# A change to a kernel

A Trainium2 kernel in raw Bass. Each change is traced through the code before it is run; then its result is given, and at the end why.

## The inputs

From the reference program:

~~~python
D_MODEL = 1024
BATCH = 1
SEQ = 512
DEPTH = 2
GRID_W = 64
CTX_LEN = 256
Q_BLOCK = 128
EPS = 1e-6
ROPE_BASE = 10000.0
H_A = 8
Q_LORA = 384
KV_LORA = 256
NOPE_A = 64
ROPE_A = 32
V_A = 64
H_B = 4
DH_B = 64
V_B = 2 * DH_B
D_FF = 2816
CONV_W = 3
QKV_B = H_B * 2 * DH_B
IN_W = Q_LORA + KV_LORA + ROPE_A + 3 * QKV_B + 2 * D_MODEL
A_HEADS = 8
HEAD_DIM = 64
A_WIDTH = A_HEADS * HEAD_DIM
IDX_HEADS = 4
IDX_DIM = 64
TOPK_MAX = 256
ATTN_SCALE = HEAD_DIM ** -0.5
IDX_SCALE = (IDX_DIM ** -0.5) * (IDX_HEADS ** -0.5)
ROPE_THETA = 500000.0
ROT_DIM = HEAD_DIM // 4
B_HEADS = 4
B_DK = 32
B_DV = 64
B_KWIDTH = B_HEADS * B_DK
B_VWIDTH = B_HEADS * B_DV
GATE_RANK = 16
GATE_TAU = 16.0
CHUNK = 64
POOL_WINDOWS = (2, 4, 8, 16)
C_GROUPS = 4
C_GROUP_DIM = 64
C_WIDTH = C_GROUPS * C_GROUP_DIM
MIX_WIDTH = A_WIDTH + B_VWIDTH + C_WIDTH
IN_WIDTH = sum(SPLIT_SIZES)
CONV_WIDTH = 3
_drawn_inputs = setup_inputs
def setup_inputs(seed=0):
    out = dict(first_inputs(seed))
    for name, value in second_inputs(seed + 1).items():
        if name != "x":
            out[name + "_2"] = value
    return out
def setup_inputs(seed=0):
    import zlib
    import numpy as np
    out = dict(_drawn_inputs(seed))
    spreads = {}
    factors = {'g_mix': 5.568,
     'g_ffn': 3.047,
     'g_q': 8.0,
     'g_kv': 8.0,
     'lam_q1': 4.593,
     'lam_k1': 4.801,
     'lam_q2': 4.577,
     'lam_k2': 5.167,
     'g_sub': 4.843,
     'conv_b': 4.653,
     'b_gate_2': 8.0,
     'gla_norm_g_2': 5.886,
     'norm2_g_2': 2.749,
     'conv_b_2': 6.677,
     'final_norm_g_2': 2.842}
    for name, (base, spread) in spreads.items():
        noise = np.random.default_rng([zlib.crc32(name.encode()), seed]).standard_normal(out[name].shape)
        drawn = base * np.exp(spread * noise) if base else spread * noise
        out[name] = __import__('jax').numpy.asarray(drawn.astype(out[name].dtype))
    for name, factor in factors.items():
        out[name] = (out[name] * factor).astype(out[name].dtype)
    return out
~~~

## The kernel

This version passes the check below. Parts that the changes do not touch are left out, as marked.

~~~python
import math
import numpy as np
import concourse.bass as bass
import concourse.mybir as mybir
from concourse.alu_op_type import AluOpType as ALU
P = 128
D = 1024
DC = D // P
CTX, SEQ = 256, 512
TOK = CTX + SEQ
LAYERS = 2
EPS = 1e-6
# ... lines 13 to 15 left out
H_B, DH_B = 4, 64
# ... lines 17 to 20 left out
MODS = 6 * DC
HEADS, HD = 8, 64
# ... lines 23 to 30 left out
HALVES = (256, 128, 64, 32, 16)
QT = SEQ // P
NORM_BANK = 7
TILE_COLS = P
SLAB_TILES = 8
SLAB = SLAB_TILES * TILE_COLS
RAW_SLOTS, SPLIT_SLOTS = 2, 2
# ... lines 38 to 47 left out
    at, n = {}, 0
# ... lines 49 to 58 left out
        at[name] = (n, width)
# ... lines 60 to 66 left out
HALF = FC // 2
BOTH_DOWN = HALF * DC // SLAB_TILES
# ... lines 69 to 75 left out
ADA_GROUPS = ([(0, m) for m in range(2 * DC)], [(0, m) for m in range(2 * DC, MODS)],
              [(1, m) for m in range(2 * DC, MODS)], [(1, m) for m in range(2 * DC)])
ADA_VECTORS = (2, 2, 1, 2)
ADA_SLOTS = (0, 2, 6, 8)
# ... lines 80 to 83 left out
ADA_AFTER = {**{n: 2 for n in range(2, 8)}, 8: 1, 9: 1, **{n: 2 for n in range(10, 15)}, 21: 5, 22: 3}
# ... lines 85 to 89 left out
    return sum(len(range(slot, len(tiles), slots)) for tiles, slots in zip(ADA_GROUPS[1:group], ADA_SLOTS[1:])
               if slot < slots)
class Count:
    def __init__(self, n=0):
        self.n, self.i, self.per = n, None, 0
    def add(self, k=1):
        self.n += k
        return self
    def now(self, back=0, times=1):
        v = (self.n - back) * times
        return v if self.i is None else self.i * (self.per * times) + v
    def enter(self, i, per):
        self.i, self.per, self.start = i, per, self.n
    def leave(self, turns):
        assert self.n == self.start + self.per, (self.n, self.start, self.per)
        self.i, self.n = None, self.start + self.per * turns
# ... lines 106 to 115 left out
        for c, _ in self.counts:
# ... lines 117 to 119 left out
BOTH = [(0, CTX), (CTX, SEQ)]
LAT = [(CTX, SEQ)]
def roped(tiles):
    events, pending = [], None
    for name, groups, rope in tiles:
        events += [("gemm", name, g) for g in groups]
        if pending is not None:
            events.append(("rot", pending, None))
        pending = name if rope else None
    if pending is not None:
        events.append(("rot", pending, None))
    return events
def tile_of(name, groups):
    return [("gemm", name, g) for g in groups]
def lora_events(l):
    G = groups_of(l)
    events = [e for m in range(3) for e in tile_of(("cq", m), G)]
# ... lines 137 to 143 left out
def up_events(l):
    G = groups_of(l)
    after = {("qr", 0): ("dq", 3), ("qr", 1): ("qr", 0), ("qn", 0): ("qr", 1)}
    events = []
# ... lines 148 to 160 left out
    for kind, name, g in units:
# ... lines 162 to 165 left out
    total, done, at = sum(w for w, _ in pieces), 0.0, 0
# ... lines 167 to 185 left out
    kind, m = name
    if kind in ("qr", "qn"):
# ... lines 188 to 191 left out
def plain(*names):
    return [("gemm", name, g) for name in names for g in LAT]
GATE_ROW, KEY_ROW = 32, 64
IN2_INDEX = (plain(("qi", 0), ("qi", 1), "kgw") + [("rot", ("qi", 0), None), ("rot", ("qi", 1), None)]
# ... lines 196 to 203 stand in the diff
          for l in range(LAYERS)]
POOL_SLABS = [range(n + 5, n + 20) for n in IN2_AT]
# ... lines 206 to 210 left out
def build(nc, wstream, ada_w, c_in, params, x_in, rope_tab, pos_in, cnt_in, ada_first, c_cols, out):
    from contextlib import ExitStack
    ctx = ExitStack()
    with ctx:
# ... lines 215 to 240 left out
        def ph(name, kb, shape, dt=F32):
            return sb(name, shape, dt, at=PH + int(kb * KB))
# ... lines 243 to 254 left out
        SEQS = (TOK, SEQ)
# ... lines 256 to 269 left out
        rot = [[ph(f"rot{l}{i}", a + 2 * i, [P, SEQ]) for i in range(2)] for l, a in enumerate((127, 135))]
# ... lines 271 to 293 left out
        h2 = ph("h2", 0, [P, 2, DC, SEQ], F32R)
# ... lines 295 to 307 left out
        qa = ph("qa", 32, [P, 4, SEQ])
        ka = ph("ka", 40, [P, 4, SEQ])
        va = ph("va", 48, [P, QT, 512])
# ... lines 311 to 315 left out
        rb = ph("rb", 70, [P, 2, SEQ])
# ... lines 317 to 325 left out
        cos2 = ph("cos2", 81, [P, SEQ])
        sin2 = ph("sin2", 83, [P, SEQ])
# ... lines 328 to 335 left out
        att_diag = [ph(f"att_diag{i}", a, [P, SEQ]) for i, a in enumerate((97, 125, 141, 127))]
        tmp = [ph(f"tmp{i}", 130 + 2 * i, [P, SEQ]) for i in range(4)]
        pos = ph("pos", 126, [P, SEQ], I32)
        win = [ph(f"win{i}", 138 + 4.125 * i, [P, 2, PAD + SEQ]) for i in range(2)]
        cnt = ph("cnt", 122, [P, 2, SEQ])
# ... lines 341 to 353 stand in the diff
            return par[rows, a + j:a + j + w]
        def banks(b, n):
            return ps[:, b:b + 2, :].rearrange("p b n -> p (b n)")[:, 0:n]
# ... lines 357 to 359 left out
        raw_ready = [sem(f"raw_ready{i}") for i in range(RAW_SLOTS)]
        hi_split = sem("hi_split")
        split_done = sem("split_done")
        slab_used = sem("slab_used")
# ... lines 364 to 367 left out
        ada_ready = [sem(f"ada_ready{i}") for i in range(max(ADA_SLOTS))]
# ... lines 369 to 375 left out
        acc_taken = sem("acc_taken")
# ... lines 377 to 383 left out
        full_ready = sem("full_ready")
        hi_ready = sem("hi_ready")
# ... lines 386 to 390 left out
        rot_done = sem("rot_done")
# ... lines 392 to 402 left out
        o_ready = sem("o_ready")
        o_taken = sem("o_taken")
# ... lines 405 to 431 left out
        def _(sp):
# ... lines 433 to 435 left out
            def reload(turn, s):
                sp.wait_ge(split_done, turn * RAW_SLOTS + (s + 1 - RAW_SLOTS))
# ... lines 438 to 442 left out
            def load_c(group):
                sp.wait_ge(ada_space, group)
                sp.dma_start(ada_c[group][:, :, :], c_in[:, 0:ADA_VECTORS[group], :]).then_inc(c_loaded, 16)
            def load_tile(group, n):
# ... lines 447 to 449 left out
                sp.dma_start(ada_t[group][n % slots][:, :], ada_w[first + n]).then_inc(ada_ready[n % slots], 16)
# ... lines 451 to 461 left out
            end = max(ADA_AFTER) + 3 + RAW_SLOTS - (max(ADA_AFTER) + 3) % RAW_SLOTS
# ... lines 463 to 470 left out
            for group, first in ((2, DOWN_AT[0]), (3, DOWN_AT[1])):
                load_turns(end // RAW_SLOTS, first // RAW_SLOTS)
                ahead, tiles, n = first + RAW_SLOTS, len(ADA_GROUPS[group]), 0
                end = -(-(ahead + BOTH_DOWN) // RAW_SLOTS) * RAW_SLOTS
                for g in range(first // RAW_SLOTS * RAW_SLOTS, end):
                    reload(g // RAW_SLOTS, g % RAW_SLOTS)
# ... lines 477 to 483 stand in the diff
                assert n == tiles
            load_turns(end // RAW_SLOTS, N_SLABS // RAW_SLOTS)
# ... lines 486 to 490 left out
        def _(pe):
            slab, res, sq, hl = Count(), Count(), Count(), Count()
            items, outs, norms, added = Count(), Count(), Count(), Count()
            def open_slab():
                slab.add()
                pe.wait_ge(split_done, slab.now())
                return split[:, (slab.n - 1) % SPLIT_SLOTS]
            owner = {}
            def open_acc(n, bank=None):
                res.add()
                if bank is not None:
                    if bank in owner:
                        pe.wait_ge(acc_taken, owner[bank])
                    owner[bank] = res.n
                    return ps[:, bank, 0:n]
                if res.n > ACC_BANKS or res.i is not None:
                    pe.wait_ge(acc_taken, res.now(back=ACC_BANKS))
                return ps[:, (res.n - 1) % ACC_BANKS, 0:n]
            def product(o, w, t, a, first, last):
                wh, wl = (w[:, j, t * P:(t + 1) * P] for j in range(2))
                nc.tensor.matmul(o, wh, a[0], start=first, stop=False)
                nc.tensor.matmul(o, wh, a[1], start=False, stop=False)
                return nc.tensor.matmul(o, wl, a[0], start=False, stop=last)
            def gemm(w, t0, K, act, g, closes, bank=None, signal=acc_ready):
                o = open_acc(g[1], bank)
                for k in range(K):
                    mm = product(o, w, t0 + k, act(k, g), k == 0, k == K - 1)
                if closes:
                    mm.then_inc(slab_used, 1)
                else:
                    mm.then_inc(signal, 1)
            def rotate(perm, src, after, bank=None):
                pe.wait_ge(acc_taken, after)
                o = open_acc(SEQ, bank)
                nc.tensor.matmul(o, col(perm, 0, P), src, start=True, stop=True).then_inc(acc_ready, 1)
            def norm(segs, sums, heads=1):
                tiles = norm_sums(segs, sums, heads)
                norm_spread(0, tiles, heads)
            def norm_sums(segs, sums, heads=1):
                norms.add()
                if norms.n > 1:
                    pe.wait_ge(var_ready, norms.now(back=1))
                weight = col("ones") if heads == 1 else col("headsum", 0, P)[:, 0:P:DV]
                tiles = [[c0 + t * P for c0, n in groups for t in range(n // P)] for _, groups in segs]
# ... lines 535 to 563 left out
            def own(t):
                return lambda k, g: (t[:, 0, k, 0:g[1]], t[:, 1, k, 0:g[1]])
# ... lines 566 to 661 left out
            def mla(l):
# ... lines 663 to 674 left out
                G = groups_of(l)
# ... lines 676 to 678 left out
                        placed["tiles"] = norm_sums([(3, own_tokens(l, G)), (2, BOTH)], sumL[l])
                    elif what == "spread":
                        norm_spread(0, placed["tiles"])
# ... lines 682 to 785 left out
                def fill(i, part):
                    for kind, name, g, k in fills[i][part]:
                        if kind == "rot":
                            rotate(perm(name), src(name), at[name], bank=NORM_BANK)
                            rots.add()
                            continue
                        if k == 0:
                            if name not in at:
                                at["w"] = open_slab()
                            at["o"] = open_acc(g[1], NORM_BANK)
                            at[name] = res.n
                        mm = product(at["o"], at["w"], k, cols(h_hl)(k, g), k == 0, k == DC - 1)
                        if k == DC - 1:
                            mm.then_inc(slab_used if closes_slab(name, g) else acc_ready, 1)
# ... lines 800 to 843 left out
            def wait_rot():
                pe.wait_ge(rot_done, rots.now())
# ... lines 846 to 860 left out
            def mixed(l):
                G = groups_of(l)
# ... lines 863 to 908 left out
            def chunk_norm(groups, sums, first=0):
                tiles = [(c0 - first) // P + t for c0, n in groups for t in range(n // P)]
# ... lines 911 to 961 left out
            def ffn_both():
                chunk_norm(BOTH, sumN[0])
                for half in range(2):
# ... lines 965 to 972 left out
                    for m in range(DC):
                        os = [open_acc(g[1]) for g in BOTH]
                        for k in range(HALF):
# ... lines 976 to 980 left out
                            for o, g in zip(os, BOTH):
                                mm = product(o, w, t % SLAB_TILES, wide(k, g), k == 0, k == HALF - 1)
                                if g == BOTH[-1] and t % SLAB_TILES == SLAB_TILES - 1:
                                    mm.then_inc(slab_used, 1)
# ... lines 985 to 990 left out
            def in2(l):
                src = {"qa": qa, "ka": ka, "qi": qi}
                def projections(events, at=None):
                    project(events, lambda name: (0, DC, True, True, LAT[-1]), lambda name: own(h2),
                            lambda name: "perm_2",
                            lambda name: ki[:, :] if name == "ki" else src[name[0]][:, name[1], :], layer=l, at=at)
# ... lines 997 to 1004 left out
            def index_logits(t, h):
# ... lines 1006 to 1008 left out
                pe.wait_ge(rot_done, rots.now() + INDEX_ROTS)
# ... lines 1010 to 1014 left out
            def gla(l):
                for c in range(2):
                    pe.wait_ge(pool_ready, l + 1)
                    o = open_acc(SEQ)
                    nc.tensor.matmul(o, col(f"w_pool{l}", c * P, P), tmp[c][:, :], start=True, stop=True).then_inc(acc_ready, 1)
                pe.wait_ge(acc_taken, res.now())
                pe.wait_ge(qk_ready, (l + 1) * 10)
                def products(p):
# ... lines 1023 to 1031 left out
                    for lev in (4, 2, 3):
                        half = HALVES[lev]
                        for j in range(QT):
                            for k0 in (0,) if lev != 3 else (0, 2 * half):
                                for h in heads:
                                    if lev == 4:
                                        mm = block_product(h, 2, j * P, lev, j * P, P, j * P, P)
                                    else:
# ... lines 1040 to 1051 stand in the diff
                        v = vb[:, j, h * DV:(h + 1) * DV]
                        mm = nc.tensor.matmul(o[:, j * P:(j + 1) * P], v, att_diag[h][:, j * P:(j + 1) * P],
                                              start=j == 0, stop=j == QT - 1)
                        if j < QT - 1:
                            at = (0, 4 * P, 3 * P)[j]
                            nc.tensor.matmul(o[:, (j + 1) * P:SEQ], v, att_off_t[h][:, at:at + (QT - 1 - j) * P],
# ... lines 1058 to 1069 stand in the diff
                        r = slice(HD * a, HD * a + HD)
                        mm = nc.tensor.matmul(ps[:, 2 * (i % 2) + a, 0:(t + 1) * P], qa[r, j, t * P:(t + 1) * P],
                                              ka[r, j, 0:(t + 1) * P], start=True, stop=True)
                    mm.then_inc(s_ready, 1)
                def turn_maps(i):
# ... lines 1075 to 1078 left out
                    for a in range(2):
                        for k in range(t + 1):
                            mm = nc.tensor.transpose(ps[:, 4 + a, k * P:(k + 1) * P], p2[i % 3][:, a, k * P:(k + 1) * P],
                                                     col("ident", 0, P))
                    mm.then_inc(t_ready, 1)
# ... lines 1084 to 1106 stand in the diff
                normed.add(n)
                exped.add(2 * n)
                outs.add(n)
                maps.add(2 * n)
            def mixed2(l):
                pe.wait_ge(o_taken, outs.now())
                tiles = norm_sums([(1, [(0, SEQ)])] * 2, sumG, heads=2)
# ... lines 1114 to 1135 left out
        def _(act):
            res, acc, slab, sq, full = Count(), Count(), Count(), Count(), Count()
            norms, squared, rots, items, outs = (Count() for _ in range(5))
            merges, steps, idx, spreads = (Count() for _ in range(4))
            cut = Count()
            copy = ACT.Copy
            def take(n, closes, bank=None):
                res.add()
                if closes:
                    slab.add()
                    act.wait_ge(slab_used, slab.now())
                else:
                    acc.add()
                    act.wait_ge(acc_ready, acc.now())
                return ps[:, (res.n - 1) % ACC_BANKS if bank is None else bank, 0:n]
            def bring(dst, src, func=copy, closes=False, **kw):
                nc.scalar.activation(dst, src, func, **kw).then_inc(acc_taken, 1)
                if closes:
                    split_high()
            def split_high():
# ... lines 1156 to 1159 left out
                act.wait_ge(raw_ready[n % RAW_SLOTS], n // RAW_SLOTS * 16 + 16)
                if n >= SPLIT_SLOTS:
                    act.wait_ge(slab_used, n - SPLIT_SLOTS + 1)
                nc.scalar.activation(split[:, n % SPLIT_SLOTS, 0, :], raw[:, n % RAW_SLOTS, :], copy).then_inc(hi_split, 1)
            def pass_slab():
                slab.add()
                act.wait_ge(slab_used, slab.now())
# ... lines 1167 to 1171 left out
            def squares(src, chunks, groups, first, ring):
                act.wait_ge(acc_taken, res.now())
                c = span(groups)
                for k in range(chunks):
                    dst = first
                    if k:
                        squared.add()
                        dst = ring[squared.n % 2]
                        if squared.n > 2:
                            act.wait_ge(sq_summed, squared.now(back=2))
                    nc.scalar.activation(dst[:, c], src(k), ACT.Square).then_inc(sq_ready, 1)
# ... lines 1183 to 1187 left out
            def square_part(m, g, sums, ring, first=0):
                res.add()
                act.wait_ge(acc_taken, res.now())
                dst = sums
                if m:
                    squared.add()
                    dst = ring[squared.n % 2]
# ... lines 1195 to 1197 left out
            def raise_chunk(m, gains, double=False):
# ... lines 1199 to 1203 left out
                for i in range(2 if double else 1):
                    dst = sumR[i]
                    if m:
                        squared.add()
                        dst = sqR[squared.n % 2]
# ... lines 1209 to 1230 left out
            def span(groups):
                return slice(groups[0][0], groups[-1][0] + groups[-1][1])
# ... lines 1233 to 1267 left out
            def mla(l):
                G = groups_of(l)
# ... lines 1270 to 1330 left out
                def fill(i, part):
                    for kind, name, g, k in fills[i][part]:
                        if k == DC - 1:
                            settle(l, kind, name, g, bank=NORM_BANK)
# ... lines 1335 to 1372 left out
            def mixed(l):
                G = groups_of(l)
# ... lines 1375 to 1474 left out
            def ffn_both(l):
# ... lines 1476 to 1478 left out
                def tile(m, j):
                    full.add()
                    convs.add()
                    act.wait_ge(full_ready, full.now(back=2))
# ... lines 1483 to 1488 left out
                    act.wait_ge(full_ready, full.now())
                    nc.scalar.activation(gw_hl[:, 0, m, :], cbw[:, :], copy).then_inc(hi_ready, 1)
                for half in range(2):
# ... lines 1492 to 1494 left out
                    for m in range(DC):
# ... lines 1496 to 1498 left out
                        if half == 0:
                            res.add(len(BOTH))
                            if m == DC - 1:
                                pass_slab()
                                act.wait_ge(acc_taken, res.now())
# ... lines 1504 to 1509 left out
            def in2(l):
                act.dma_start(cnt[:, :, :], cnt_in).then_inc(rope_in, 16)
                dsts = {"qa": qa, "ka": ka, "qi": qi, "rb": rb}
                whole = {"qb": qb, "kb": kb}
                z, t = tmp[2][:, :], tmp[3][:, :]
                inv = lambda t: rstd[:, (QT if l == 0 else 0) + t:(QT if l == 0 else 0) + t + 1]
                def gemm(name):
                    o = take(SEQ, True)
                    if name == "kgw":
                        nc.scalar.activation(ki[KEY_ROW:P, :], o[KEY_ROW:P, :], copy)
                        nc.scalar.activation(ki[0:P - KEY_ROW, :], o[KEY_ROW:P, :], copy)
                        nc.scalar.activation(wi_rows[0:IDX_HEADS, :], o[0:IDX_HEADS, :], copy, scale=IDX_SCALE)
                        r = slice(GATE_ROW, GATE_ROW + GATE_RANK)
                        bring(wi_rows[r, :], o[r, :], closes=True)
                    elif isinstance(name, str):
                        bring(whole[name][:, :], o, closes=True)
                    elif name[0] == "uc":
                        bring(uc[:, name[1], PAD:], o, closes=True)
                    elif name[0] == "qa":
# ... lines 1529 to 1535 stand in the diff
                        elif kind == "gemm":
                            gemm(name)
                        elif kind == "turn":
                            o = take(QT * IDX_HEADS, False).rearrange("p (t h) -> p t h", h=IDX_HEADS)
                            for t in range(QT - 1):
                                nc.scalar.activation(wi[:, t, :], o[:, t, :], ACT.Identity, scale=inv(t))
                            bring(wi[:, QT - 1, :], o[:, QT - 1, :], ACT.Identity, scale=inv(QT - 1))
                        elif kind == "gate":
                            bring(z, take(SEQ, False), ACT.Identity, bias=col(f"b_gate{l}"))
                        else:
                            o = take(SEQ, False)
                            if j >= 2:
                                act.wait_ge(rot_done, rots.now() + j - 1)
# ... lines 1549 to 1557 stand in the diff
                    roots(QT, QT)
                projections(IN2_INDEX[1:2], 0)
                take_spread(*((rs_x, rs_in) if l == 0 else (rs_in,)))
                projections(IN2_INDEX[2:], 0)
                projections(IN2_PLAIN, INDEX_ROTS)
                act.wait_ge(acc_taken, res.now())
                step(nc.scalar.activation(t, z, ACT.Abs))
                pass_slab()
                step(nc.scalar.activation(t, t, ACT.Exp, scale=-1.0))
                pass_slab()
                nc.scalar.activation(t, t, ACT.Ln, bias=col("ones", 0)).then_inc(gate_ln, 1)
# ... lines 1569 to 1578 stand in the diff
                        nc.scalar.activation(buf[:, lev, :], buf[:, lev, :], ACT.Exp, scale=sign / GATE_TAU).then_inc(lev_e, 1)
            def index_relu(t, h):
                nk = (t + 1) * P
                idx.add()
                act.wait_ge(idx_ready, idx.now())
                if idx.n > 2 * IDX_HEADS:
                    act.wait_ge(score_step, idx.now() - 2 * IDX_HEADS)
# ... lines 1586 to 1595 stand in the diff
                    mix_high(k)
                for p in range(2):
                    pairs.add()
                    act.wait_ge(att_ready, pairs.now())
# ... lines 1600 to 1605 stand in the diff
                n = len(STEPS_2)
                def exps(i):
                    nk, st = (STEPS_2[i][1] + 1) * P, stat[:, i % 2, :]
                    for a in range(2):
                        act.wait_ge(s_max, maxed.now() + 2 * i + a + 1)
                        p = p2[i % 3][:, a, 0:nk]
                        nc.scalar.activation(p, p, ACT.Exp, bias=st[:, a:a + 1], scale=-1.0,
                                             accum_out=st[:, 2 + a:3 + a]).then_inc(p_ready, 1)
# ... lines 1614 to 1627 stand in the diff
                        exps(i + 2)
# ... lines 1629 to 1634 stand in the diff
            def mixed2(l):
                roots(2 * 2 * QT)
                for k in (4, 5):
                    full.add()
                    act.wait_ge(full_ready, full.now())
# ... lines 1640 to 1660 left out
        def _(dve):
            res, vs, sqs, norms, his, added, ada = (Count() for _ in range(7))
            outs, silus, merges = Count(), Count(), Count()
            idx, pairs, levels, measured, tables = Count(), Count(), Count(), Count(), Count()
            rots, spreads, scored, exped = (Count() for _ in range(4))
            cut = Count()
            def split_low(k=1):
# ... lines 1668 to 1687 left out
            def v(ins):
                vs.add()
                ins.then_inc(v_step, 1)
                dve.wait_ge(v_step, vs.now())
            def span(groups):
                return slice(groups[0][0], groups[-1][0] + groups[-1][1])
# ... lines 1694 to 1708 left out
            def reciprocal_roots(segs, heads=1):
# ... lines 1710 to 1712 left out
                for _, groups, n_feat in segs:
                    tiles = sum(n for _, n in groups) // P
# ... lines 1715 to 1731 left out
            def low(src, dst, shift=None):
                dve.wait_ge(hi_ready, his.add().now())
                if shift is None:
                    ins = nc.vector.tensor_tensor(dst[1], src, dst[0].bitcast(F32), ALU.subtract)
                else:
                    for c, value in shift:
                        ins = nc.vector.scalar_tensor_tensor(dst[1][:, c], src[:, c], value, dst[0][:, c].bitcast(F32),
                                                             ALU.add, ALU.subtract)
                ins.then_inc(hl_ready, 1)
# ... lines 1741 to 1874 left out
            def rope(dst, rotated, cos, sin):
                v(nc.vector.tensor_tensor(rotated, rotated, sin, ALU.mult))
                v(nc.vector.tensor_tensor(dst, dst, cos, ALU.mult))
                return nc.vector.tensor_tensor(dst, dst, rotated, ALU.add)
# ... lines 1879 to 1950 left out
                def fill(i):
                    for part in fills[i]:
                        for kind, name, g, k in part:
                            if k == DC - 1:
                                settle(l, kind, name, g)
# ... lines 1956 to 2000 left out
            def mixed(l):
                G = groups_of(l)
# ... lines 2003 to 2056 left out
                for m in range(DC):
                    for g in G:
                        closes = g == G[-1]
# ... lines 2060 to 2093 left out
            def take_scaled(dst, slab, factors):
                res.add()
                dve.wait_ge(slab_used, slab + 1)
                nc.vector.tensor_tensor(dst, ps[:, (res.n - 1) % ACC_BANKS, :], factors, ALU.mult).then_inc(acc_taken, 1)
                dve.wait_ge(acc_taken, res.now())
            def take_residual(m, g, gate, slab):
# ... lines 2100 to 2102 left out
                else:
                    dve.wait_ge(slab_used, slab + 1)
# ... lines 2105 to 2109 left out
                ins.then_inc(acc_taken, 1)
                dve.wait_ge(acc_taken, res.now())
# ... lines 2112 to 2139 left out
            def ffn_both(l):
# ... lines 2141 to 2143 left out
                def tile(m, j, chunk):
                    split_low()
                    res.add(2)
                    dve.wait_ge(acc_taken, res.now())
# ... lines 2148 to 2150 left out
                    dve.wait_ge(acc_taken, res.now())
# ... lines 2152 to 2154 left out
                    nc.vector.tensor_tensor(cbw[:, :], saw[:, :], cbw[:, :], ALU.mult).then_inc(full_ready, 1)
                    low(cbw[:, :], [gw_hl[:, p, chunk, :] for p in range(2)])
                for half in range(2):
# ... lines 2158 to 2162 left out
                    group, closed, done = 2 + half, 0, 0
                    free_place()
                    for m in range(DC):
                        for t in range(m * HALF, (m + 1) * HALF):
                            if t % SLAB_TILES == SLAB_TILES - 1 and t < DC * HALF - 1:
# ... lines 2168 to 2177 stand in the diff
                        for g in BOTH:
                            closes = m == DC - 1 and g == BOTH[-1]
                            take_residual(m, g, mod[:, l, 5 * DC + m, lat_col(g)],
                                          DOWN_AT[half] + BOTH_DOWN - 1 if closes else None)
# ... lines 2182 to 2207 left out
            def in2(l):
                dsts = {"qa": qa, "ka": ka, "qi": qi}
                def results(events, j, beside=None):
                    for kind, name, g in events:
# ... lines 2212 to 2216 left out
                        elif kind == "rot":
                            dve.wait_ge(acc_taken, res.now())
                            dst = ki[:, :] if name == "ki" else dsts[name[0]][:, name[1], :]
                            rope(dst, rot2[j % 2][:, :], cos2[:, :], sin2[:, :]).then_inc(rot_done, 1)
                            if beside is not None:
                                beside(j)
# ... lines 2223 to 2232 stand in the diff
                    second_roots()
                results(IN2_INDEX[1:2], 0)
# ... lines 2235 to 2237 left out
                nc.vector.tensor_tensor(cos2[:, :], cos_t[:, :], rs_in[:, :], ALU.mult).then_inc(tab_made, 1)
                nc.vector.tensor_tensor(sin2[:, :], sin_t[:, :], rs_in[:, :], ALU.mult).then_inc(tab_made, 1)
# ... lines 2240 to 2245 left out
                dve.wait_ge(acc_taken, res.now())
# ... lines 2247 to 2292 left out
            def distances(lev):
# ... lines 2294 to 2302 left out
                nc.vector.tensor_scalar(qd[:, lev, :], z, limit, None, ALU.min).then_inc(lev_d, 1)
                nc.vector.tensor_scalar(kd[:, lev, :], z, -limit, None, ALU.max).then_inc(lev_d, 1)
                measured.add(2)
            def decayed(lev):
                levels.add(2)
                dve.wait_ge(lev_e, levels.now())
                nc.vector.scalar_tensor_tensor(qd[:, lev, :], qb[:, :], DK ** -0.5, qd[:, lev, :], ALU.mult, ALU.mult)\
# ... lines 2310 to 2316 stand in the diff
                    mix_low(k)
                causal = col("gla_mask", 0, P).unsqueeze(1).to_broadcast([P, QT, P])
                blocks = lambda t: t.rearrange("p (j i) -> p j i", i=P)
                dve.wait_ge(rot_done, rots.now())
                for p in range(2):
                    pairs.add()
                    dve.wait_ge(att_ready, pairs.now())
                    for h in range(2):
# ... lines 2325 to 2330 stand in the diff
                    t = STEPS_2[i][1]
                    nk, st = (t + 1) * P, stat[:, i % 2, :]
# ... lines 2333 to 2343 left out
                        ins = nc.vector.tensor_scalar(p, p, st[:, 4 + a:5 + a], None, ALU.mult)
                    ins.then_inc(p_normed, 1)
# ... lines 2346 to 2358 stand in the diff
                        maxima(i + 2)
                    if i:
# ... lines 2361 to 2366 stand in the diff
                exped.add(2 * n)
                outs.add(n)
            def mixed2(l):
                segs = [(1, [(0, SEQ)], DV)] * 2
                add_squares(segs, sumG, None)
                reciprocal_roots(segs, heads=2)
                silus.add()
# ... lines 2374 to 2382 stand in the diff
                    take_residual(m, LAT[0], None, OUT2_AT[l] + m)
                    split_low()
                    raised_low(m, lambda m: col(f"norm2{l}", m), 1)
# ... lines 2386 to 2401 left out
        def _(pool):
            steps = Count()
            def v(ins):
                steps.add()
                ins.then_inc(g_step, 1)
                pool.wait_ge(g_step, steps.now())
            def split_low(n):
                pool.wait_ge(hi_split, n + 1)
                nc.gpsimd.tensor_tensor(split[:, n % SPLIT_SLOTS, 1, :], raw[:, n % RAW_SLOTS, :],
                                        split[:, n % SPLIT_SLOTS, 0, :].bitcast(F32), ALU.subtract).then_inc(split_done, 1)
            def window(g, width):
                last, to, back = uc if g == 0 else win[(g - 1) % 2], win[g % 2], width // 2
# ... lines 2414 to 2418 left out
            for l in range(LAYERS):
# ... lines 2420 to 2429 left out
                pool.wait_ge(acc_taken, result)
# ... lines 2431 to 2453 left out
                for n, t in enumerate((qb, kb)):
                    pool.wait_ge(acc_taken, result + n + 1)
# ... lines 2456 to 2537 left out
def weight_stream(a):
    stream = np.zeros((N_SLABS, P, SLAB_TILES, P), np.float32)
    at = [0]
    def slab(tiles):
        for j, t in enumerate(tiles):
            stream[at[0], :, j, 0:t.shape[1]] = t
        at[0] += 1
    def rows(w, cols):
        return [w[k * P:(k + 1) * P, cols] for k in range(w.shape[0] // P)]
    def span(c0, n=P):
        return slice(c0, c0 + n)
# ... lines 2549 to 2560 left out
    def ffn_halves(up, down):
        for half in range(2):
# ... lines 2563 to 2565 left out
            part = down[half * HALF * P:(half + 1) * HALF * P]
            tiles = [t for m in range(DC) for t in rows(part, span(m * P))]
# ... lines 2568 to 2585 left out
        slab([t for j in range(H_A // 2) for t in rows(kn, span(j * P))])
# ... lines 2587 to 2608 left out
    for l in range(LAYERS):
# ... lines 2610 to 2614 left out
        parts[:, span(GATE_ROW, GATE_RANK)] = w[:, span(2628, GATE_RANK)]
        parts[:, span(KEY_ROW, HD)] = w[:, span(1792, HD)]
        slab(rows(parts, span(0)))
        for c0 in (2644, 2772, 1860, 1988, 2372, 2500):
# ... lines 2619 to 2626 stand in the diff
    assert at[0] == USED_SLABS, (at[0], USED_SLABS)
    return stream.reshape(N_SLABS, P, SLAB)
# ... lines 2629 to 2662 left out
~~~

## The check

Each version is built for the chip and then run in the instruction-level simulator with its race detector on. The run must end, and the outputs must be finite and agree with the reference within bounds. A version can fail by a data race, a semaphore race, a deadlock, NaN or inf, wrong values, a read of memory that it has not written, or a refusal by the build. The simulator fills memory that was never written with NaN and refuses most reads of bytes that still belong to an earlier tile.

## Change 1, to the kernel above

~~~diff
--- before.py
+++ after.py
@@ -196,8 +196,19 @@
              + plain(("uc", 0)) + [("rot", "ki", None), ("turn", "wi", None)])
 IN2_PLAIN = (plain(("uc", 1)) + indexed(1) + plain("qb") + indexed(2) + plain("kb") + indexed(3)
              + plain(("rb", 0), ("rb", 1)) + [("gate", "z", None)])
-IN2_ROPED = roped([((name, m), LAT, True) for name in ("qa", "ka") for m in range(HEADS * HD // P)])
-INDEX_ROTS, IN2_ROTS = 3, 3 + 2 * HEADS * HD // P
+IN2_ROPED = roped([((name, m), LAT, True) for m in range(2) for name in ("qa", "ka")])
+INDEX_ROTS, IN2_ROTS = 3, 3 + 4
+LATE_PAIR, LAST_PAIR = 2, 3
+def late_pieces(i):
+    if i < 4:
+        return [[("gemm", ("qa", LAST_PAIR), 2 * i)], [("gemm", ("qa", LAST_PAIR), 2 * i + 1)]]
+    if i == 4:
+        return [[("rot", ("qa", LAST_PAIR), 0)], [("gemm", ("ka", LAST_PAIR), 0), ("gemm", ("ka", LAST_PAIR), 1)]]
+    if i < 8:
+        return [[("gemm", ("ka", LAST_PAIR), 2 * i - 8)], [("gemm", ("ka", LAST_PAIR), 2 * i - 7)]]
+    return [[("rot", ("ka", LAST_PAIR), 0)] if i == 8 else [], []]
+def late_ends(i):
+    return [(kind, name) for part in late_pieces(i) for kind, name, k in part if kind == "rot" or k == DC - 1]
 STEPS_2 = [(j, t) for j in range(HEADS // 2) for t in range(QT)]
 MIX_ORDER = (6, 7, 0, 1, 2, 3, 4, 5)
 IN2_AT = [LAYERS * (MIX_SLABS + OUT_SLABS) + BOTH_SLABS + FFN_SLABS + l * (IN2_SLABS + OUT_SLABS + FFN_SLABS)
@@ -341,13 +352,14 @@
         rot2 = [ph(f"rot2{i}", 126 + 2 * i, [P, SEQ]) for i in range(2)]
         gcum = ph("gcum", 94, [P, SEQ])
         ones2 = ph("ones2", 96, [P, SEQ])
-        mix = ph("mix", 0, [P, DC, SEQ])
+        mix = [ph(f"mix{k}", a, [P, SEQ]) for k, a in enumerate((134, 136, 134, 136, 130, 132, 143, 145))]
+        rot3 = [ph(f"rot3{i}", 56 + 2 * i, [P, SEQ]) for i in range(2)]
         sumG = [ph(f"sumG{i}", 94 + 2 * i, [P, SEQ]) for i in range(2)]
         unG = [ph(f"unG{i}", 98 + 2 * i, [P, SEQ]) for i in range(2)]
         p2 = [ph(f"p2{i}", 102 + 4 * i, [P, 2, SEQ]) for i in range(3)]
         pT2 = [ph(f"pT2{i}", 114 + 4 * i, [P, 2, SEQ]) for i in range(2)]
         top8 = ph("top8", 108, [P, 8])
-        mix_hl = [ph(f"mix_hl{k}", a, [P, 2, SEQ], F32R) for k, a in enumerate((78, 82, 122, 126, 56, 66, 62, 74))]
+        mix_hl = [ph(f"mix_hl{k}", a, [P, 2, SEQ], F32R) for k, a in enumerate((122, 142.5, 78, 82, 56, 66, 62, 74))]
         ps = ctx.enter_context(nc.psum_tensor("ps", [P, 8, BANK], F32))
         def col(name, j=0, w=1, rows=slice(0, P)):
             a, _ = COLS[name]
@@ -477,7 +489,7 @@
                     if g == ahead:
                         load_c(group)
                     if g >= ahead:
-                        upto = ADA_SLOTS[group] + tiles * max(g - ahead - RAW_SLOTS, 0) // (BOTH_DOWN - 3)
+                        upto = ADA_SLOTS[group] + tiles * max(g - ahead - RAW_SLOTS, 0) // (BOTH_DOWN - 4)
                         for _ in range(min(upto, tiles) - n):
                             load_tile(group, n)
                             n += 1
@@ -1040,12 +1052,17 @@
                                         mm = block_product(h, 2, j * P + k0 + half, lev, j * P + k0, half,
                                                            j * P + k0 + half, half, k0)
                     mm.then_inc(att_ready, 1)
+                whole = lambda k, g: own(h2)(k, (0, SEQ))
                 products(0)
+                gemm(open_slab(), 0, DC, whole, (0, SEQ), True, bank=6)
                 pe.wait_ge(att_off, pairs.now() + 1)
                 pe.wait_ge(att_masked, pairs.now() + 1)
                 products(1)
                 pairs.add(2)
+                rotate("perm_2", qa[:, LATE_PAIR, :], owner[6], bank=7)
+                gemm(open_slab(), 0, DC, whole, (0, SEQ), True, bank=6)
             def gla_values(p):
+                pe.wait_ge(acc_taken, owner[6 + p])
                 for j in range(QT):
                     for h in (2 * p, 2 * p + 1):
                         o = ps[DV * (h % 2):DV * (h % 2) + DV, 6 + p, :]
@@ -1058,12 +1075,26 @@
                                              start=False, stop=False)
                 mm.then_inc(o_ready, 1)
             def dsa(l):
-                wait_rot()
                 n = len(STEPS_2)
+                late = {"qa": qa, "ka": ka}
+                at = {}
                 pe.wait_ge(att_off, pairs.now())
                 pe.wait_ge(att_masked, pairs.now())
+                def fill(i, part):
+                    for kind, name, k in late_pieces(i)[part]:
+                        if kind == "rot":
+                            rotate("perm_2", late[name[0]][:, name[1], :], owner[7], bank=7)
+                            continue
+                        if k == 0:
+                            at["w"], at["o"] = open_slab(), open_acc(SEQ, 7)
+                        mm = product(at["o"], at["w"], k, own(h2)(k, (0, SEQ)), k == 0, k == DC - 1)
+                        if k == DC - 1:
+                            mm.then_inc(slab_used, 1)
                 def scores(i):
                     j, t = STEPS_2[i]
+                    if t == 0 and j != 1:
+                        rots.add(2 if j else 0)
+                        wait_rot()
                     if i >= 2:
                         pe.wait_ge(s_max, maps.now() + 2 * (i - 1))
                     for a in range(2):
@@ -1084,23 +1115,29 @@
                 def value(i):
                     j, t = STEPS_2[i]
                     pe.wait_ge(t_taken, items.now() + i + 1)
-                    pe.wait_ge(o_taken, outs.now() + max(i - 1, 0))
+                    pe.wait_ge(o_taken, outs.now() + i)
                     for k in range(t + 1):
                         for a in range(2):
                             h = 2 * j + a
-                            mm = nc.tensor.matmul(ps[HD * a:HD * a + HD, 6 + i % 2, 0:P], va[:, k, h * HD:(h + 1) * HD],
+                            mm = nc.tensor.matmul(ps[HD * a:HD * a + HD, 6, P * (i % 2):P * (i % 2 + 1)],
+                                                  va[:, k, h * HD:(h + 1) * HD],
                                                   pT2[i % 2][:, a, k * P:(k + 1) * P], start=k == 0, stop=k == t)
                     mm.then_inc(o_ready, 1)
                 scores(0)
                 scores(1)
+                rotate("perm_2", ka[:, LATE_PAIR, :], owner[6], bank=7)
                 for p in range(2):
                     gla_values(p)
                 outs.add(2)
                 for i in range(n):
                     if i + 2 < n:
                         scores(i + 2)
+                    if i == 0:
+                        pe.wait_ge(o_taken, outs.now())
+                    fill(i, 0)
                     if i:
                         value(i - 1)
+                    fill(i, 1)
                     turn_maps(i)
                 value(n - 1)
                 items.add(n)
@@ -1529,7 +1566,8 @@
                         bring(qa[:, name[1], :], o, closes=True, scale=-HD ** -0.5)
                     else:
                         bring(dsts[name[0]][:, name[1], :], o, closes=True)
-                def projections(events, j, beside=None):
+                def projections(events, j, beside=()):
+                    beside = list(beside)
                     for kind, name, g in events:
                         if kind == "idx":
                             index_relu(*name)
@@ -1549,9 +1587,9 @@
                             else:
                                 act.wait_ge(tab_made, 2 * (l + 1))
                             bring(rot2[j % 2][:, :], o)
-                            if beside is not None:
-                                beside(j)
                             j += 1
+                        if beside:
+                            decays(*beside.pop(0))
                 projections(IN2_INDEX[:1], 0)
                 roots(QT)
                 if l == 0:
@@ -1569,10 +1607,10 @@
                 pass_slab()
                 token_major(QT, 512, 1, lambda t: va[:, t, :], inv)
                 token_major(QT, 256, 2, lambda t: vb[:, t, :], inv)
-                projections(IN2_ROPED, INDEX_ROTS, beside=lambda j: decays(j - INDEX_ROTS))
+                projections(IN2_ROPED, INDEX_ROTS, beside=((0, 1), (2,), (3,), (4,)))
                 rots.add(IN2_ROTS)
-            def decays(lev):
-                if 0 <= lev < len(HALVES):
+            def decays(*levs):
+                for lev in levs:
                     for buf, sign in ((qd, 1.0), (kd, -1.0)):
                         levels.add()
                         act.wait_ge(lev_d, levels.now())
@@ -1586,10 +1624,25 @@
                 nc.scalar.activation(relu[t % 2][h][:, 0:nk], ps[:, ACC_BANKS + h, 0:nk], ACT.Relu).then_inc(relu_ready, 1)
             pairs, levels = Count(), Count()
             def mix_high(k):
-                nc.scalar.activation(mix_hl[k][:, 0, :], mix[:, k, :], copy).then_inc(hi_ready, 1)
+                nc.scalar.activation(mix_hl[k][:, 0, :], mix[k][:, :], copy).then_inc(hi_ready, 1)
+            def late_tile(name):
+                kind, j = name
+                bank = 6 if j == LATE_PAIR else 7
+                o = take(SEQ, True, bank)
+                if kind == "qa":
+                    bring(qa[:, j, :], o, closes=True, scale=-HD ** -0.5)
+                else:
+                    bring(ka[:, j, :], o, closes=True)
+            def late_rot():
+                o, k = take(SEQ, False, 7), lates.n
+                lates.add()
+                if k % 4 >= 2:
+                    act.wait_ge(rot_done, rots.now() + k % 4 - 1)
+                bring(rot3[k % 2][:, :], o)
+            lates = Count()
             def gla(l):
                 for c in range(2):
-                    bring(mix[:, 6 + c, :], take(SEQ, False), ACT.Identity, scale=col(f"pool_scale{l}", c))
+                    bring(mix[6 + c][:, :], take(SEQ, False), ACT.Identity, scale=col(f"pool_scale{l}", c))
                 act.wait_ge(acc_taken, res.now())
                 act.wait_ge(qk_ready, (l + 1) * 10)
                 for k in (6, 7):
@@ -1600,6 +1653,10 @@
                     for h in range(2):
                         ins = nc.scalar.activation(att_off_t[2 * p + h][:, :], banks(3 * h, 6 * P), copy)
                     ins.then_inc(att_off, 1)
+                    if p == 0:
+                        late_tile(("qa", LATE_PAIR))
+                late_rot()
+                late_tile(("ka", LATE_PAIR))
                 act.wait_ge(rb_scaled, l + 1)
                 nc.scalar.activation(rb[:, :, :], rb[:, :, :], ACT.Silu).then_inc(silu_done, 1)
             def dsa(l):
@@ -1614,14 +1671,17 @@
                 def high(j):
                     act.wait_ge(o_taken, outs.now() + QT * (j + 1))
                     mix_high(j)
+                late_rot()
                 exps(0)
                 exps(1)
                 for p in range(2):
                     outs.add()
                     act.wait_ge(o_taken, outs.now())
-                    squares(lambda _: mix[:, 4 + p, :], 1, [(0, SEQ)], sumG[p], None)
+                    squares(lambda _: mix[4 + p][:, :], 1, [(0, SEQ)], sumG[p], None)
                 for i in range(n):
                     nk = (STEPS_2[i][1] + 1) * P
+                    for kind, name in late_ends(i):
+                        late_rot() if kind == "rot" else late_tile(name)
                     act.wait_ge(t_ready, items.now() + i + 1)
                     nc.scalar.activation(pT2[i % 2][:, :, 0:nk], ps[:, 4:6, 0:nk], copy).then_inc(t_taken, 1)
                     if i + 2 < n:
@@ -1629,6 +1689,7 @@
                     if i and i % QT == 0:
                         high(i // QT - 1)
                 high(n // QT - 1)
+                rots.add(4)
                 items.add(n)
                 maxed.add(2 * n)
                 outs.add(n)
@@ -2168,10 +2229,10 @@
                                 split_low()
                                 if closed == 1:
                                     dve.wait_ge(c_ready, group + 1)
-                                end = min(len(ADA_GROUPS[group]) * closed // (BOTH_DOWN - 3), len(ADA_GROUPS[group]))
+                                end = min(len(ADA_GROUPS[group]) * closed // (BOTH_DOWN - 4), len(ADA_GROUPS[group]))
                                 ada_tiles(group, done, end - done)
                                 closed, done = closed + 1, end
-                                if closed == BOTH_DOWN - 2:
+                                if closed == BOTH_DOWN - 3:
                                     add_bias(group)
                                     if half:
                                         gains_of(l + 1, 0)
@@ -2223,10 +2284,10 @@
                             j += 1
                 def gate_beside(j):
                     n = j - INDEX_ROTS
-                    if n == 1:
+                    if n == 0:
                         dve.wait_ge(qk_scaled, 2 * (l + 1))
-                    if 0 <= n - 1 < len(HALVES):
-                        decayed(n - 1)
+                        decayed(0)
+                    decayed(n + 1)
                 reciprocal_roots([(DC, [(0, SEQ)], D)])
                 results(IN2_INDEX[:1], 0)
                 if l == 0:
@@ -2310,7 +2371,7 @@
                     .then_inc(qk_ready, 1)
                 nc.vector.tensor_tensor(kd[:, lev, :], kb[:, :], kd[:, lev, :], ALU.mult).then_inc(qk_ready, 1)
             def mix_low(k):
-                low(mix[:, k, :], (mix_hl[k][:, 0, :], mix_hl[k][:, 1, :]))
+                low(mix[k][:, :], (mix_hl[k][:, 0, :], mix_hl[k][:, 1, :]))
             def gla(l):
                 res.add(2)
                 for k in (6, 7):
@@ -2325,6 +2386,20 @@
                         ins = nc.vector.tensor_tensor(blocks(att_diag[2 * p + h][:, :]), blocks(ps[:, 3 * h + 2, :]), causal,
                                                       ALU.mult)
                     ins.then_inc(att_masked, 1)
+                    res.add()
+                    split_low()
+                    if p == 0:
+                        res.add()
+                    else:
+                        late_rope(("qa", LATE_PAIR), res.now(back=1))
+            def late_rope(name, taken):
+                kind, j = name
+                dst, k = (qa if kind == "qa" else ka)[:, j, :], lates.n
+                lates.add()
+                dve.wait_ge(acc_taken, taken)
+                rope(dst, rot3[k % 2][:, :], cos2[:, :], sin2[:, :]).then_inc(rot_done, 1)
+                rots.add()
+            lates = Count()
             def dsa(l):
                 n = len(STEPS_2)
                 def maxima(i):
@@ -2346,13 +2421,14 @@
                 def out_tile(i):
                     j, t = STEPS_2[i]
                     dve.wait_ge(o_ready, outs.now() + i + 1)
-                    nc.vector.tensor_copy(mix[:, j, t * P:(t + 1) * P], ps[:, 6 + i % 2, 0:P]).then_inc(o_taken, 1)
+                    nc.vector.tensor_copy(mix[j][:, t * P:(t + 1) * P], ps[:, 6, P * (i % 2):P * (i % 2 + 1)])\
+                        .then_inc(o_taken, 1)
                 maxima(0)
                 maxima(1)
                 for p in range(2):
                     outs.add()
                     dve.wait_ge(o_ready, outs.now())
-                    nc.vector.tensor_copy(mix[:, 4 + p, :], ps[:, 6 + p, :]).then_inc(o_taken, 1)
+                    nc.vector.tensor_copy(mix[4 + p][:, :], ps[:, 6 + p, :]).then_inc(o_taken, 1)
                 for i in range(n):
                     normalise(i)
                     if i + 2 < n:
@@ -2361,6 +2437,15 @@
                         out_tile(i - 1)
                         if i % QT == 0:
                             mix_low(i // QT - 1)
+                    if i == 0:
+                        res.add()
+                        late_rope(("ka", LATE_PAIR), res.now())
+                    for kind, name in late_ends(i):
+                        res.add()
+                        if kind == "rot":
+                            late_rope(name, res.now())
+                        else:
+                            split_low()
                 out_tile(n - 1)
                 mix_low(n // QT - 1)
                 scored.add(n)
@@ -2374,9 +2459,9 @@
                 dve.wait_ge(silu_done, silus.now())
                 wait_spread()
                 for k in range(2):
-                    v(nc.vector.scalar_tensor_tensor(unG[k][:, :], mix[:, 4 + k, :], col(f"gla_g{l}", k),
+                    v(nc.vector.scalar_tensor_tensor(unG[k][:, :], mix[4 + k][:, :], col(f"gla_g{l}", k),
                                                      spread(ACC_BANKS, k * QT, SEQ), ALU.mult, ALU.mult))
-                    nc.vector.tensor_tensor(mix[:, 4 + k, :], unG[k][:, :], rb[:, k, :], ALU.mult).then_inc(full_ready, 1)
+                    nc.vector.tensor_tensor(mix[4 + k][:, :], unG[k][:, :], rb[:, k, :], ALU.mult).then_inc(full_ready, 1)
                 for k in (4, 5):
                     mix_low(k)
                 for m in range(DC):
@@ -2619,8 +2704,9 @@
             slab(rows(w, span(c0)))
         by_k(w, 1024, 512, 4)
         by_k(w, 2116, 256, 2)
-        for m in range(8):
+        for m in range(HEADS * HD // P):
             slab(rows(w, span(m * P)))
+            slab(rows(w, span(HEADS * HD + m * P)))
         for m in range(DC):
             slab(rows(a["w_out_2"][l], span(m * P)))
         ffn(a["w_up_2"][l], a["w_down_2"][l])
~~~

### Trace

1. The hunks, in order.
- Events: `IN2_ROPED` keeps pairs 0 and 1 in order qa0, ka0, qa1, ka1; `IN2_ROTS` = 7; `late_pieces` and `late_ends` are new.
- Buffers: `mix` leaves 0..16 for 134, 136, 134, 136, 130, 132, 143, 145 (2 KiB each); `rot3` at 56 and 58; `mix_hl` moves to 122, 142.5, 78, 82, 56, 66, 62, 74.
- SP and DVE ada pacing: divisor `BOTH_DOWN - 4`, bias at `BOTH_DOWN - 3`.
- PE: late gemms in bank 6 or 7, rotations in bank 7, values in bank 6 alone, `fill` in `dsa`.
- ACT: `beside` list, `decays(*levs)`, `late_tile`, `late_rot`.
- DVE: `gate_beside`, `late_rope`, extra `split_low`, `out_tile` from bank 6.
- Stream: qa and ka tiles interleaved.

2. Do the slabs match? The stream gives qa0, ka0, qa1, ka1, qa2, ka2, qa3, ka3. PE opens four in `IN2_ROPED`, two in `gla` (qa2, ka2), then qa3 at i=0 and ka3 at i=4. `late_pieces`: i=0 has k 0,1; i=3 has 6,7; i=4 has the rotation and ka k 0,1; i=5 has 2,3; i=7 has 6,7; i=8 the rotation. Every k occurs once, and the orders agree.

3. Result counting, with base R after the two pool results. PE: qa2 R+1, rot R+2, ka2 R+3, rot R+4, qa3 R+5, rot R+6, ka3 R+7, rot R+8. ACT takes them in exactly that order. DVE adds two at p=0 and one at p=1, so `late_rope(("qa", LATE_PAIR), res.now(back=1))` waits for R+2. At i=0 it waits for R+4; `late_ends` adds the other four at i=3, 4, 7, 8. The layer total stays 16, so later counts hold, those of Pool included.

4. Bank 6 in `gla`: `products(0)` covers `3 * h` to `3 * h + 2`, banks 0..5. The last earlier readers of 6 and 7 are the index relus on ACT. PE has waited `acc_taken, res.now()`, and ACT's queue is strict FIFO by the Trainium skill's PSUM page, with later ACT results in that count. The ka2 gemm waits `owner[6]` (R+1), and `gla_values(p)` waits `owner[6 + p]`: R+3 and R+4. Closed.

5. Bank 7 in `dsa`: at i=0 `pe.wait_ge(o_taken, outs.now())` covers DVE's copies of banks 6 and 7 before `fill(0, 0)`. Each reopen waits `owner[7]`. Does PE then write bank 6 while DVE reads its other half? The skill's PSUM page forbids that even at disjoint columns. `value(i)` now waits `outs.now() + i`, so out tile i-1 has been copied first. `start` clears bits in the bank only over the quadrants written, and a=0 and a=1 are in different quadrants; the finished half keeps its data. Closed.

6. Deadlock in `gla`? ACT after `att_off` p=0 takes qa2, whose gemm PE issued before waiting for `att_off`. DVE's p=0 `split_low` needs the high half ACT makes there. PE's rotation waits R+1 and its ka2 slab (second of the pair) is already split or will be by this chain. DVE's p=1 `split_low` needs ACT's ka2 take, which needs only PE. No loop.

7. Deadlock in `dsa`? ACT's first `late_rot` needs PE's rotation, after `scores(0)` and `scores(1)`; `scores(0)` waits for 7 rotations and the `att_*` pairs. At i=3 ACT waits for the slab closed in `fill(3, 1)`, after `value(2)`, which needs `t_taken` 3 (ACT i=2) and out tile 1 (DVE i=2). At i=4 PE needs R+5, taken at ACT i=3, then R+6 for `open_acc`, taken at ACT's top of i=4. At i=8 ACT needs `fill(8, 0)`, after `scores(10)`, which needs `maxima(8)` from DVE i=6. Every edge points backwards.

8. Rotations: `scores` adds 2 at j=2 (called at i=6), ropes done at DVE p=1 and i=0; 2 at j=3 (called at i=10), ropes done at i=4 and i=8. The ring: k=2 waits `rots.now() + 1`, k=3 `+ 2`, and ACT adds 4 at the end. DVE adds four through `late_rope`; PE adds 2+2. All agree for layer 1.

9. Decays: the roped events are gemm, gemm, rot, gemm, rot, gemm, rot, rot. `if beside` runs after every event, giving levels 0,1 then 2, 3, 4. DVE on its four rots does `decayed` 0 and 1, then 2, 3, 4, ten `qk_ready` in all. Where `distances` is called is left out; it is not part of `gate_beside`.

10. Memory. `mix_hl[2]` (78..82) and `mix_hl[3]` (82..86) lie over `cos2` (81) and `sin2` (83), now read until i=8; they are written at i=12 and the end, after `o_taken` counts later in DVE's queue. `mix_hl[0]` (122..126) meets `att_diag[1]` (125), read by `gla_values(0)` long before i=4. `mix_hl[1]` (142.5..146.5) meets `mix[6]`, `mix[7]` and `att_diag[2]` (141..143), all finished by i=8. `mix[2]` reuses `mix[0]`: first written at DVE i=9, while `mix_low(0)` ran at i=4 behind `hi_ready`. `mix[3]` at i=13 against `mix_low(1)` at i=8. `h2` (0..32) stays whole because `mix` has left it.

11. Does `rot3` (56..60) hit `vb`, still read by `gla_values`? The declarations of `vb`, `qb`, `kb`, `qi` are left out. `mix_hl[6]` (62..66) is written just after the `qk_ready` wait, which fits `qb` and `kb` there, and `vb` in 66..70 where `mix_hl[5]` is written only in `mixed2`. That is consistent but not proved. `att_off_t` is also left out; 129..141 holds none of the `att_diag` tiles, so `mix[4]` and `mix[5]` meet none of those.

12. Ada pacing, with `BOTH_DOWN` 11 from 22 chunks: group 2 has 32 tiles, 32·7//7 = 32 at closed 7, and the bias follows when closed becomes 8. SP's slab first+c+3 offers 6 + 32(c-1)//7, enough for 32c//7 (step at most 5), and its reload needs only slabs DVE has split. SP reaches a factor of at least 8, so `n == tiles`. Group 3, 16 tiles with 8 slots, is looser. Closed.

13. Values: `h2` is unscaled as before; `cos2` and `sin2` carry the root, and `late_tile` keeps the `-HD ** -0.5` scale. `perm_2` rotates after the raw tile is taken, before `late_rope` rewrites it.

14. Weighing: no printed line gives a fault. The riskiest access is PE's write in bank 6 beside DVE's read, closed by `pe.wait_ge(o_taken, outs.now() + i)`; the remaining doubt is the unseen placement around 56..60 and 142..147. The forecast is a pass.

Verdict before the run: it passes the check (chance of passing: 77 in 100).

### Result

The version passed the check. It also gave the right result on a Trainium2 chip.

## Why change 1 passed

A near version failed with a data race:

~~~text
PsumBankConflict: PSUM bank conflict (core 0): PE WRITE(ps) and the earlier DVE READ(ps) both use PSUM bank 6, partitions 0-31, and nothing orders them: the earlier instruction is DVE instruction #2138 and engine PE is only synchronized with DVE instructions through #2133.
Prior Instruction I-23296 : DVE TensorCopy wait:S[o_ready]>=83 out=[dt.float32@mix0_292_set:[[512, 128], [1, 128]]] in=[dt.float32@ps_set+3072:[[4096, 128], [1, 128]]]  update:S[o_taken]++1
[cut]
~~~

From that version to this one:

~~~diff
--- before.py
+++ after.py
@@ -1116,5 +1116,5 @@
                     j, t = STEPS_2[i]
                     pe.wait_ge(t_taken, items.now() + i + 1)
-                    pe.wait_ge(o_taken, outs.now() + max(i - 1, 0))
+                    pe.wait_ge(o_taken, outs.now() + i)
                     for k in range(t + 1):
                         for a in range(2):
~~~

The riskiest place is bank 6. The change moves every value tile from `6 + i % 2` to bank 6, alternating only the column half `P * (i % 2)`, while DVE's `out_tile` copies the other half. Different columns of one bank and quadrant still collide, by the Trainium skill's PSUM page; the simulator applies the same rule by bank and partitions.

The line that holds it is `pe.wait_ge(o_taken, outs.now() + i)`. After `outs.add(2)`, `outs.now()` covers the two GLA copies, so `value(i)` starts only when tiles 0 to i-1 have been copied out.

The near version kept `max(i - 1, 0)`, so `value(1)` waited for no tile copy. Its message names a DVE TensorCopy from `ps_set+3072`, which is 6 × 512, the first half of bank 6, into `mix0` at offset 0. That is `out_tile(0)`. The PE write is not printed, but it is likely `value(1)`. PE was synchronized with DVE only through #2133, and the copy is #2138. In the kernel before the change the looser wait was sound, because neighbouring tiles used banks 6 and 7 and `value(i)` reused only the bank of tile i-2.

Bank 7's handover to the late projections is kept by `if i == 0: pe.wait_ge(o_taken, outs.now())` and then by `owner[7]`. No run removes those.

The trace in hindsight. Step 5 decided it: it asked whether PE writes bank 6 while DVE reads its other half, and closed it with "`outs.now() + i`". The near version's conflict confirms that risk, and step 14 ranked it first.

Recounted: results R+1 to R+8, ropes at p=1 and i=0, 4, 8, and 32·7//7 = 32 tiles with `BOTH_DOWN` 11.

Step 11 guessed where `vb`, `qb` and `kb` lie, and did not place `att_off_t`. Step 3's remark on Pool and step 4's claim about the last earlier readers of banks 6 and 7 also rested partly on left-out lines, as did step 12's pacing. The pass leaves no placement fault around 56..60 or 142..147 that the check sees; the right result on the chip agrees for that run.

To carry over. When PSUM tiles that alternated between two banks are packed into column halves of one bank, recheck the wait before each write: it must cover the read of the immediately preceding tile, since disjoint columns of one bank and quadrant still conflict.
